# A change to a kernel

A Trainium2 kernel in raw Bass. Each change is traced through the code before it is run; then its result is given, and at the end why.

## The inputs

From the reference program:

~~~python
D_MODEL = 2048
BATCH = 1
SEQ = 256
DEPTH = 1
HEAD_DIM = 128
MIX_WIDTH = D_MODEL
A_HEADS = MIX_WIDTH // (2 * HEAD_DIM)
B_HEADS = MIX_WIDTH // (2 * HEAD_DIM)
A_WIDTH = A_HEADS * HEAD_DIM
B_WIDTH = B_HEADS * HEAD_DIM
DIFF_DIM = HEAD_DIM // 2
IN_WIDTH = 3 * A_WIDTH + 3 * B_WIDTH
DILATED_CONFIGS = ((128, 1), (512, 4), (2048, 16))
ROPE_THETA = 500000.0
ROPE_FRACTION = 4
D_FF = ((-(-8 * D_MODEL // 3) + 255) // 256) * 256
Q_BLOCK = 128
RMS_EPS = 1e-6
SUBLN_EPS = 1e-5
NEG_INF = -1e30
RET_HEADS = 4
RET_HEAD_DIM = 256
RET_WIDTH = RET_HEADS * RET_HEAD_DIM
RET_CHUNK = 128
RET_ROPE_THETA = 10000.0
MOBA_HEADS = 8
MOBA_HEAD_DIM = 128
MOBA_WIDTH = MOBA_HEADS * MOBA_HEAD_DIM
MOBA_BLOCK = 256
MOBA_TOPK = 3
MOBA_Q_CHUNK = 64
ROT_DIM = MOBA_HEAD_DIM // 4
D_FF_2 = 5632
CONV_WIDTH = 3
EPS = 1e-6
IN_SIZES = (RET_WIDTH, RET_WIDTH, RET_WIDTH, RET_WIDTH,
            MOBA_WIDTH, MOBA_WIDTH, MOBA_WIDTH,
            D_MODEL, D_MODEL)
def setup_inputs(seed=0):
    out = dict(first_inputs(seed))
    for name, value in second_inputs(seed + 1).items():
        if name != "x":
            out[name + "_2"] = value
    return out
def setup_inputs(seed=0):
    import zlib
    import numpy as np
    out = dict(_drawn_inputs(seed))
    spreads = {}
    factors = {'lambda_qk': 8.0,
     'subln': 3.861,
     'norm_ffn': 3.301,
     'ret_norm_w_2': 3.313,
     'conv_b_2': 8.0}
    for name, (base, spread) in spreads.items():
        noise = np.random.default_rng([zlib.crc32(name.encode()), seed]).standard_normal(out[name].shape)
        drawn = base * np.exp(spread * noise) if base else spread * noise
        out[name] = __import__('jax').numpy.asarray(drawn.astype(out[name].dtype))
    for name, factor in factors.items():
        out[name] = (out[name] * factor).astype(out[name].dtype)
    return out
~~~

## The kernel

This version passes the check below. Parts that the changes do not touch are left out, as marked.

~~~python
from collections import namedtuple
from contextlib import ExitStack
import numpy as np
import concourse.bass as bass
from concourse import mybir
from concourse.alu_op_type import AluOpType as ALU
F32 = mybir.dt.float32
F32R = mybir.dt.float32r
ACT = mybir.ActivationFunctionType
AX_X = mybir.AxisListType.X
P = 128
S = 256
TOK = S // P
D = 2048
KD = D // P
N = 512
C = 4
Q = D // N
FF = 5632
NF = FF // N
HD = 128
RD = 256
RING = 4
# ... lines 24 to 26 left out
QKV_COL = {"A": (0, 1024, 2048), "B": (3072, 4096, 5120),
           "R": (0, 1024, 2048, 3072), "M": (4096, 5120, 6144)}
GR_COL, GM_COL = 7168, 9216
KIND = "AABBRRMM"
HEADS = [2 if k == "R" else 4 for k in KIND]
HEAD0 = [sum(HEADS[:r]) for r in range(len(KIND))]
ORDER = "P1 P3 P5 G2 U2 P6 U3 P7 G3 P2 P4 D0 D1 D2 D3".split()
# ... lines 34 to 45 stand in the diff
    return ORDER
def tiles_of(*letters, n=Q):
    return [f"{c}{j}" for c in letters for j in range(n)]
def round_order(r):
# ... lines 50 to 59 stand in the diff
              (("round", 2), round_order(2)), (("round", 3), round_order(3))]
    stages += [(("down", i), tiles_of("D")) for i in range(1, 4)]
    def ffn(which):
        return ([((f"ffn{which}", 0), tiles_of("a", "b"))] +
                [((f"ffn{which}", i), order_of(which, i)) for i in range(1, NF)] +
                [((f"ffn{which}", NF), tiles_of("D"))])
    stages += ffn(1) + [(("round", r), round_order(r)) for r in range(4, 8)]
    stages += [(("merge", n), merge_order(n)) for n in range(Q)] + [(("merge", Q), tiles_of("D"))] + ffn(2)
    return stages
PROGRAM = program()
STAGE_T, STEP = {}, {}
STEPS = 0
for stage_, names_ in PROGRAM:
    STAGE_T[stage_] = STEPS
    for name_ in names_:
        STEP[stage_, name_] = STEPS
        STEPS += 1
ROUND_T = [STAGE_T["round", r] for r in range(8)]
DOWN_T = [STAGE_T["down", i] for i in range(4)]
MERGE_T = [STAGE_T["merge", n] for n in range(Q + 1)]
FFN1_T, FFN1_DOWN_T = STAGE_T["ffn1", 0], STAGE_T["ffn1", NF]
FFN2_T, FFN2_DOWN_T = STAGE_T["ffn2", 0], STAGE_T["ffn2", NF]
# ... lines 82 to 88 stand in the diff
def s_phase(stage):
    if stage[0] == "round" and stage[1] < 4:
        return "rounds1"
    return stage[0] if stage[0] in ("ffn1", "ffn2") else "rounds2"
def turn_steps(r):
    if r in UNIT_ROUNDS and KIND[r] != "R":
        return STEP[("round", r), "v0"], STEP[("round", r), "v2"]
    if r in UNIT_ROUNDS:
# ... lines 97 to 123 stand in the diff
N_GAINS = 89
def keys_of(kind, qt):
    return (qt + 1) * P if kind == "M" else S
Load = namedtuple("Load", "weight row col slot release")
Step = namedtuple("Step", "slot count")
Sum = namedtuple("Sum", "count slot other other_count made")
def plan_weights():
    loads, steps, sums, more_free = [], [], {}, {}
    free = [-1] * RAW_SLOTS
    count = [0] * RAW_SLOTS
    def load(weight, row, col, release, slots=RING):
        slot = min(range(slots), key=lambda k: free[k])
# ... lines 136 to 141 left out
    def project(weight, cols):
        for col in cols:
            for j in range(Q):
                tile(weight, j * N, col)
    def down(weight, row):
        for n in range(Q):
            tile(weight, row, n * N)
    def with_products(order, a_weight, a_col, b_weight, b_col, down_weight=None, down_row=0, slots=RING):
        b = len(steps)
        at = {name: b + k for k, name in enumerate(order)}
        where = {"B11": (a_weight, 0, a_col), "B12": (b_weight, 0, b_col),
                 "B21": (a_weight, N, a_col), "B22": (b_weight, N, b_col),
# ... lines 154 to 160 stand in the diff
        def need(name):
            if name not in here:
                here[name] = load(*where[name], release.get(name, at.get(name)), slots)
            return here[name]
        for name in order:
            if name in T_FORMS:
                mine, other = need(T_FORMS[name][0]), need(T_FORMS[name][1])
                sums[at[name]] = Sum(len(sums) + 1, mine.slot, other.slot, other.count, made[name])
                steps.append(Step(mine.slot, None))
            else:
                steps.append(need(RAW_FORMS.get(name, name)))
    def ffn(which, down_weight, a_weight, a_col, b_weight, b_col):
        free[RING:] = [len(steps) + 9] * (RAW_SLOTS - RING)
        project(a_weight, [a_col])
        project(b_weight, [b_col])
        for i in range(1, NF):
            with_products(order_of(which, i), a_weight, a_col + i * N, b_weight, b_col + i * N, down_weight,
                          (i - 1) * N, RAW_SLOTS)
        more_free[which] = max(free[RING:])
        down(down_weight, (NF - 1) * N)
    def block_round(r, weight):
        cols = [c + r % 2 * N for c in QKV_COL[KIND[r]]]
        if r not in UNIT_ROUNDS:
# ... lines 184 to 192 stand in the diff
        if r == 1:
            down("w_out", 0)
    for i in range(1, 4):
        down("w_out", i * N)
    ffn(1, "w_down", "w_gate", 0, "w_up", 0)
    for r in range(4, 8):
# ... lines 199 to 205 stand in the diff
        for weight in ("w_ret_up_2", "w_moba_up_2"):
            for j in range(2):
                tile(weight, j * N, n * N)
        if n:
# ... lines 210 to 214 left out
def plan_pairs():
    count = [0, 0]
    pairs = {}
    def group(key, pair):
        pairs[key] = pair, count[pair]
        count[pair] += 1
    def alternate(keys, first=0):
        for k, key in enumerate(keys):
            group(key, (first + k) % 2)
    def ffn(which, first):
        alternate([(f"ffn{which}", 0, "a"), (f"ffn{which}", 0, "b")], first)
        for i in range(1, NF):
# ... lines 227 to 235 stand in the diff
            groups = 4 if KIND[r] == "R" else 3
            alternate([(*stage, g) for g in range(groups)], first)
# ... lines 238 to 263 stand in the diff
            alternate([("merge_down", n - 1, m) for m in range(Q)], 1 - last)
    alternate([("merge_down", Q - 1, m) for m in range(Q)], 1 - last)
    ffn(2, 1 - last)
    return pairs
def plan_misc_banks():
    used = [0] * 4
    before = {}
    def piece(key, banks):
        before[key] = {b: used[b] for b in banks}
# ... lines 273 to 293 left out
    def steps(t0, t1):
# ... lines 295 to 325 left out
def build(nc, ins, out):
# ... lines 327 to 332 left out
    w_hi = place("w_hi", [P, RING, C, N], F32R, base + 32 * KB)
    w_lo = place("w_lo", [P, RING, C, N], F32R, base + 64 * KB)
    x = place("x", [P, TOK, D], F32, base + 96 * KB)
    xt_hi = place("xt_hi", [P, KD, S], F32R, base + 112 * KB)
    xt_lo = place("xt_lo", [P, KD, S], F32R, base + 128 * KB)
# ... lines 338 to 345 left out
    v1 = place("v1", [P, TOK, N], F32, ph + 28 * KB + shift)
# ... lines 347 to 361 left out
    hid = place("hid", [P, TOK, N], F32, ph + 12 * KB)
# ... lines 363 to 372 left out
    v2 = place("v2", [P, TOK, N], F32, ph + 28 * KB)
# ... lines 374 to 400 left out
    h2_last_hi = place("h2_last_hi", [P, C, S], F32R, ph + 24 * KB)
    h2_last_lo = place("h2_last_lo", [P, C, S], F32R, ph + 28 * KB)
    at = ph + 75 * KB
# ... lines 404 to 417 left out
    rstd = small("rstd", 6, TOK)
# ... lines 419 to 430 left out
    assert at <= 229344
    lq = ybuf[:, 0, 0:256].rearrange("p (a b) -> p a b", a=4)
    acc = ctx.enter_context(nc.psum_tensor("acc", [P, 2, TOK, N], F32))
    misc = ctx.enter_context(nc.psum_tensor("misc", [P, 4, N], F32))
    def sem(name):
        return ctx.enter_context(nc.semaphore(name))
# ... lines 437 to 442 stand in the diff
    x_loaded = [sem(f"x_loaded{q}") for q in range(Q)]
    ident_loaded = sem("ident_loaded")
    gains_loaded = sem("gains_loaded")
    ropes_loaded = sem("ropes_loaded")
# ... lines 447 to 453 left out
    last_down_read = sem("last_down_read")
# ... lines 455 to 500 left out
    p7_copied = sem("p7_copied")
# ... lines 502 to 507 left out
    before = plan_misc_banks()
    loads, steps, sums, more_free = plan_weights()
    pairs = plan_pairs()
    def raw_tile(slot):
        return raw[:, slot] if slot < RING else raw_more[:, slot - RING]
    def pair_of(key):
        return pairs[key][0]
    def group_read(eng, key):
        pair, count = pairs[key]
        eng.wait_ge(pair_read[pair], count + 1)
    def bank_read(eng, key, b):
        eng.wait_ge(drained[b], before[key][b] + 1)
    def nth(stage):
        return SUM_STAGES.index(stage) + 1
    def s_done(stage):
        return S_PHASES.index(s_phase(stage)) + 1
    def unit_keys(stage):
        u = UNITS[stage]
        return (*stage, u.a_group), (*stage, u.b_group)
    def x_quarter(eng, stage, q):
        group_read(eng, {1: ("down", 3, q), 2: ("ffn1_down", NF - 1, q), 4: ("merge_down", Q - 1, q),
# ... lines 529 to 536 stand in the diff
            return sig_moba, sig_ret
        if KIND[r] == "R":
            return ret_g, v2
        return (stage1_k, stage1) if r < 4 else (stage2_k, stage2)
    def tile_of(w, row, col):
# ... lines 542 to 544 left out
    block = ctx.enter_context(nc.Block())
    @block.sync
    def _(sp):
# ... lines 548 to 552 left out
        for k, ld in enumerate(loads):
            if k < RING:
                load_x(k)
            if ld.release >= 0:
                sp.wait_ge(lo_ready, ld.release + 1)
            sp.dma_start(raw_tile(ld.slot), tile_of(ins[ld.weight][0], ld.row, ld.col)).then_inc(
                raw_ready[ld.slot], 16)
        orr = out.rearrange("b (a p) d -> a p (b d)", p=P)
        for tok in range(TOK):
            for q in range(Q):
                sp.wait_ge(out_act_ready if q < 2 else out_dve_ready, 2 * tok + q % 2 + 1)
                cols = slice(q * N, (q + 1) * N)
                sp.dma_start(orr[tok][:, cols], x[:, tok, cols]).then_inc(stored, 16)
        sp.wait_ge(stored, 16 * Q * TOK)
    @block.gpsimd
    def _(pool):
# ... lines 569 to 579 left out
        pool.wait_ge(lo_ready, more_free[1] + 1)
        load(decay[:], ins["decay"], tables2_loaded)
        load(rope_r[:], ins["rope_r"], tables2_loaded)
        load(causal[:], ins["causal"], tables2_loaded)
        pool.wait_ge(tile_used, STEP[("ffn2", NF - 1), "P4"] + 1)
        load(final_row[:], ins["final_norm_w_2"].partition_broadcast(P), row_loaded)
# ... lines 586 to 597 stand in the diff
                                     skip_group_check=shared)
                    end = nc.tensor.matmul(bank, lo[:, j, :], w_hi[:, t % RING, j, :], start=False,
                                           stop=last and j == C - 1, skip_group_check=shared)
            end.then_inc(signal, 1)
        def both(banks, a_hi, a_lo):
# ... lines 603 to 606 left out
        def pair_free(key):
            pair, count = pairs[key]
            if count:
                pe.wait_ge(pair_read[pair], count)
# ... lines 611 to 624 left out
        def xt_piece(phase, q):
            if phase == 0:
                pe.wait_ge(x_loaded[q], 16)
            else:
                x_quarter(pe, {1: 1, 2: 2, 3: 4}[phase], q)
            banks_free(("xt", phase, q))
            banks = (0, 1) if q % 2 == 0 else (2, 3)
            turn(x[:, :, q * N:(q + 1) * N], banks).then_inc(xt_turned, 1)
# ... lines 633 to 635 left out
        def attention(t):
            for r in range(8):
# ... lines 638 to 670 left out
                if 2 <= s < 6:
# ... lines 672 to 675 left out
                    for kt in range(TOK):
                        for qt in range(TOK):
                            if kt * P >= keys_of(KIND[r], qt):
                                continue
                            at = kt * S + (qt - kt if KIND[r] == "M" else qt) * P
# ... lines 681 to 683 left out
                if 0 <= s < 4:
# ... lines 685 to 690 left out
                    if KIND[r] == "B":
                        for c in range(2):
                            rows = slice(c * 64, (c + 1) * 64)
# ... lines 694 to 743 left out
        def small_pieces(t):
            attention(t)
            stage_turn(t)
            if t in (0, 1):
                xt_piece(0, t + 2)
# ... lines 749 to 755 stand in the diff
            for j in range(tiles):
                if phase is not None:
# ... lines 758 to 764 stand in the diff
            for n in range(Q):
                key = (what, i, n)
                pair_free(key)
                products(t0 + n, both(pair_banks(pair_of(key)), a_hi, a_lo))
                if after:
                    after(t0 + n)
        first, second = slice(0, P), slice(P, S)
        def pair_step(t, name, n, forms, s_hi, s_lo, banks, opened, free):
# ... lines 773 to 799 left out
            else:
                cs = slice(0, C) if name == "P1" else slice(C, 2 * C)
                rows = second if name == "P4" else first
                hi, lo = xt_hi[:, cs, rows], xt_lo[:, cs, rows]
            products(t, [(banks[letter], hi, lo)], first=new, shared=True)
        def ffn_iteration(ffn, i, s_hi, s_lo, ready, after):
            stage = (f"ffn{ffn}", i)
            sums_key, misc_key = (*stage, "sums"), (f"sums{ffn}", i)
            alpha, epsilon = pair_banks(pair_of(sums_key))
            beta, gamma, zeta = (misc[:, b, :] for b in range(3))
            banks = {"alpha": alpha, "beta": beta, "gamma": gamma, "zeta": zeta, "epsilon": epsilon}
# ... lines 811 to 814 left out
            for k, name in enumerate(order_of(ffn, i)):
                t = STEP[stage, name]
                if name[0] == "D":
                    key = (f"ffn{ffn}_down", i - 1, int(name[1]))
# ... lines 819 to 825 left out
        def pair_of_columns(stage, after):
            a_key, b_key = unit_keys(stage)
            bank = UNITS[stage].bank
            beta, gamma = pair_banks(pair_of(a_key))
            zeta, epsilon = pair_banks(pair_of(b_key))
            banks = {"alpha": misc[:, bank, :], "beta": beta, "gamma": gamma, "zeta": zeta, "epsilon": epsilon}
# ... lines 832 to 849 stand in the diff
                    project(ROUND_T[r] + 4 * g, ("round", r, g), 2 if r == 4 and g == 0 else None, after=after)
                pair_of_columns(("round", r), after)
            else:
                pair_of_columns(("round", r), after)
                project(STEP[("round", r), "v0"], ("round", r, 2), after=after)
# ... lines 855 to 873 left out
        def hid_turn(i):
            pe.wait_ge(hid_ready, i + 1)
            banks_free(("ffn1", i))
            turn(hid, (0, 1)).then_inc(hid_turned, 1)
# ... lines 878 to 880 left out
        def ffn1_after(i):
            def after(k, name):
# ... lines 883 to 892 left out
        down(FFN1_DOWN_T, "ffn1_down", NF - 1, ht_last_hi, ht_last_lo,
             after=lambda t: xt_piece(2, t - ROUND_T[4] + 3) if t > ROUND_T[4] - 4 else None)
# ... lines 895 to 910 left out
        def merge(n, after):
# ... lines 912 to 917 left out
            project(STEP[stage, "y0"], ("merge", n, 2), a=(ot_hi, ot_lo), tiles=2, after=after,
                    wait=None if n else ret_ready)
            project(STEP[stage, "z0"], ("merge", n, 3), a=(mt_o_hi, mt_o_lo), tiles=2, after=after,
                    wait=None if n else moba_ready)
# ... lines 922 to 925 left out
        def merge_down(t, n, after=None, a=(mg_hi, mg_lo)):
# ... lines 927 to 929 left out
        def merge_after(n):
            def after(t):
# ... lines 932 to 959 left out
        def ffn2_after(i):
            def after(k, name):
# ... lines 962 to 967 left out
            return after
        project(FFN2_T, ("ffn2", 0, "a"), 3, after=small_pieces)
        project(FFN2_T + 4, ("ffn2", 0, "b"), after=lambda t: ua_turn(0) if t == FFN2_T + 4 else None)
        for i in range(1, NF):
            ffn_iteration(2, i, s2_hi, s2_lo, h2_is_ready, ffn2_after(i))
# ... lines 973 to 984 stand in the diff
        def split(t):
            if t >= STEPS:
                return
            if t in sums:
# ... lines 989 to 994 stand in the diff
        def copy(dst, src, scale=1.0, func=ACT.Copy, **kw):
            return nc.scalar.activation(dst, src, func, scale=scale, **kw)
        def read_group(t, key, dst, scales, func=ACT.Copy):
            pair = pair_of(key)
            act.wait_ge(tile_used, t + 1)
            copy(dst[:, 0, :], acc[:, pair, 0, :], scales[:, 0:1], func)
            copy(dst[:, 1, :], acc[:, pair, 1, :], scales[:, 1:2], func).then_inc(pair_read[pair], 1)
        def s_hi_piece(phase, dst, src):
            act.wait_ge(s_sum_ready, S_PHASES.index(phase) + 1)
            copy(dst[:], src[:]).then_inc(s_hi_done, 1)
        def xt_hi_piece(phase, q):
            act.wait_ge(xt_turned, 4 * phase + q + 1)
            gain = {0: gains[:, G_ATTN1:], 1: gains[:, G_FFN1:], 2: gain2[:, :], 3: gains[:, G_FFN2:]}[phase]
            banks = (0, 1) if q % 2 == 0 else (2, 3)
# ... lines 1009 to 1127 left out
        def pair_read_by_act(t, name, n, scale, banks, dst_a, dst_b, a_free, b_free):
            alpha, epsilon = banks
            if name == "P1":
                act.wait_ge(tile_used, t + 1)
                a_free()
                copy(dst_a[:, 0, :], alpha, scale[:, 0:1]).then_inc(p1_copied, 1)
            if name == "P5":
                act.wait_ge(tile_used, t + 1)
                b_free()
                copy(dst_b[:, 0, :], epsilon, scale[:, 0:1]).then_inc(p5_copied, 1)
            if name == "P7":
                act.wait_ge(tile_used, t + 1)
                copy(dst_a[:, 1, :], alpha, scale[:, 1:2]).then_inc(p7_copied, 1)
# ... lines 1141 to 1228 left out
        def products_read(ffn, i, t, name, dst_a, dst_b):
            stage = (f"ffn{ffn}", i)
            pair_read_by_act(t, name, nth(stage), rstd[:, 1 if ffn == 1 else 4, :],
                             pair_tiles((*stage, "sums")), dst_a, dst_b,
                             lambda: act.wait_ge(hid_ready if ffn == 1 else ua_turned, i),
                             lambda: act.wait_ge(hid_turned if ffn == 1 else ub_turned, i))
# ... lines 1235 to 1334 left out
        def last_tap(i, half, dst):
            act.wait_ge((ua_turned, ub_turned)[half], i + 1)
            for j in range(C):
                col = i * C + (half * FF // P + j)
                src = misc[:, 2 * half + j // 2, (j % 2) * S:(j % 2 + 1) * S]
                end = nc.scalar.activation(dst[:, j, :], src, ACT.Identity, bias=taps[:, 3, bass.ds(col, 1)],
                                           scale=taps[:, 2, bass.ds(col, 1)])
# ... lines 1342 to 1389 left out
        for tok in range(TOK):
            for q in range(Q):
                act.wait_ge(last_down_read, Q * tok + q + 1)
# ... lines 1393 to 1397 left out
            for q in range(2):
                xs = x[:, tok, q * N:(q + 1) * N]
                copy(xs, xs, rstd[:, 5, tok:tok + 1]).then_inc(out_act_ready, 1)
    @block.vector
    def _(dve):
# ... lines 1403 to 1407 left out
        def weight_sum(t):
            dve.wait_ge(raw_ready[sums[t].other], sums[t].other_count)
            mine = raw_tile(sums[t].slot)
            nc.vector.tensor_tensor(mine, raw_tile(sums[t].other), mine, ALU.subtract).then_inc(sum_ready, 1)
        def split(t):
            for later in (t + 1, t + 2):
                if later in sums and sums[later].made == t:
                    weight_sum(later)
            if t >= STEPS:
# ... lines 1417 to 1423 stand in the diff
            if gain is None:
                return nc.vector.tensor_tensor(dst, src, hi.bitcast(F32), ALU.subtract)
            return nc.vector.scalar_tensor_tensor(out=dst, in0=src, scalar=gain, in1=hi.bitcast(F32),
                                                  op0=ALU.mult, op1=ALU.subtract)
        def xt_lo_piece(phase, q):
            gain = {0: gains[:, G_ATTN1:], 1: gains[:, G_FFN1:], 2: gain2[:, :], 3: gains[:, G_FFN2:]}[phase]
            banks = (0, 1) if q % 2 == 0 else (2, 3)
            for j in range(C):
                if j % 2 == 0:
                    dve.wait_ge(xt_hi_done, 2 * (4 * phase + q) + j // 2 + 1)
                c = C * q + j
                end = minus_hi(xt_lo[:, c, :], misc[:, banks[j // 2], (j % 2) * S:(j % 2 + 1) * S],
# ... lines 1436 to 1442 stand in the diff
                                                      op0=ALU.mult, op1=ALU.add)
            def done(ins_, letter):
                if letter in read:
                    ins_.then_inc(read[letter], 1)
            if name == "P6":
# ... lines 1448 to 1467 stand in the diff
        def pair_of_columns(t):
            if t not in UNIT_STEP:
                return
            stage, name = UNIT_STEP[t]
            scale = rstd[:, 0, :] if stage[0] == "round" and stage[1] < 4 else rstd[:, 3, :]
            a_key, b_key = unit_keys(stage)
# ... lines 1474 to 1481 stand in the diff
                for b in (0, 1) if q % 2 == 0 else (2, 3):
                    bank_read(dve, ("xt", xt_phase, q), b)
            link(nc.vector.tensor_tensor(a_all[:], xt_hi[:, 0:2 * C, :].bitcast(F32), xt_lo[:, 0:2 * C, :].bitcast(F32),
                                         ALU.add))
# ... lines 1486 to 1490 left out
            nc.vector.tensor_tensor(dst[:, 3], a12, dst[:, 1], ALU.subtract).then_inc(s_sum_ready, 1)
        def s_lo_piece(phase, lo, hi, src):
            dve.wait_ge(s_hi_done, S_PHASES.index(phase) + 1)
            nc.vector.tensor_tensor(lo[:], src[:], hi[:].bitcast(F32), ALU.subtract).then_inc(s_lo_done, 1)
        def add_group(t, key):
            pair, n = pair_of(key), key[-1]
            dve.wait_ge(tile_used, t + 1)
            xs = x[:, :, n * N:(n + 1) * N]
            nc.vector.tensor_tensor(xs, acc[:, pair], xs, ALU.add).then_inc(pair_read[pair], 1)
        def gain_quarter(q):
            for tok in range(TOK):
                xs = x[:, tok, q * N:(q + 1) * N]
                end = nc.vector.tensor_tensor(xs, xs, final_row[:, q * N:(q + 1) * N], ALU.mult)
            end.then_inc(x_gained, 1)
        def variance(zn):
# ... lines 1506 to 1512 left out
            nc.vector.tensor_scalar(var[:, zn, :], var[:, zn, :], 1.0 / D, 1e-6, ALU.mult,
                                    ALU.add).then_inc(var_ready, 1)
        def inverse(zn):
            dve.wait_ge(sd_ready, zn + 1)
            if zn != 3:
                nc.vector.reciprocal(rstd[:, zn, :], sd[:, zn, :]).then_inc(rstd_ready, 1)
# ... lines 1519 to 1522 left out
        def rope(r, j):
# ... lines 1524 to 1531 left out
            xs = st[:, :, :].rearrange("p a (h d) -> p a h d", h=nh)
# ... lines 1533 to 1542 left out
            nc.vector.tensor_tensor(xs[:, :, :, 0:rot], xs[:, :, :, 0:rot], tmp[:, :, :, :],
                                    ALU.add).then_inc(stage_roped, 1)
        def attention(t):
            for r in range(8):
# ... lines 1547 to 1549 left out
                if KIND[r] == "R":
# ... lines 1551 to 1559 left out
                    if s == 2:
                        dve.wait_ge(ysq_done, 2 + 4 * (r - 3))
                        nc.vector.tensor_scalar(hvar[:, 0:4], hsum[:, 0:4], 1.0 / RD, 1e-6, ALU.mult,
                                                ALU.add).then_inc(hvar_ready, 1)
                    if s == 4:
                        dve.wait_ge(hsd_ready, r - 1)
                        link(nc.vector.reciprocal(hrs[:, 0:4], hsd[:, 0:4]))
                        if r in UNIT_ROUNDS:
                            dve.wait_ge(ret_gate_done, [q for q in UNIT_ROUNDS if KIND[q] == "R"].index(r) + 1)
# ... lines 1569 to 1652 left out
                if KIND[r] != "B" and 3 <= s < 7:
                    h = s - 3
                    dve.wait_ge(yhi_done, HEAD0[r] + h + 1 - (12 if r > 5 else 0))
                    if r < 4:
                        slot = r % Y_SLOTS
# ... lines 1658 to 1662 left out
                if KIND[r] == "B" and s == 6:
# ... lines 1664 to 1667 left out
                    nc.vector.tensor_scalar(hvar[:, :], hvar[:, :], 1.0 / HD, 1e-5, ALU.mult,
                                            ALU.add).then_inc(hvar_ready, 1)
# ... lines 1670 to 1674 left out
                if KIND[r] == "B" and s == 8:
                    slot = r % Y_SLOTS
                    for b in range(2):
                        dve.wait_ge(out_hi_done, 2 * (r - 2) + b + 1)
                        minus_hi(yt_lo[:, slot, 2 * b:2 * b + 2, :],
                                 misc[:, 2 + b, :].rearrange("p (a b) -> p a b", a=2),
                                 yt_hi[:, slot, 2 * b:2 * b + 2, :], sub8[:, 0:1]).then_inc(drained[2 + b], 1)
        def projections(t):
# ... lines 1683 to 1689 stand in the diff
                        rope(r, j)
                    if t == turn_steps(r)[j]:
                        dve.wait_ge(stage_turned, 2 * r + j + 1)
                        dst = (qt1, kt1)[j] if r < 4 else (qt2, kt2)[j]
# ... lines 1694 to 1703 left out
        def start(t):
            if t == 2:
# ... lines 1706 to 1708 left out
                nc.vector.tensor_reduce(lams[:, 0:2], lq[:, 0:4:2, :], AX_X, ALU.add).then_inc(lam_sums_ready, 1)
# ... lines 1710 to 1743 left out
            if ROUNDS_1 and t == 4:
                s_sums("rounds1", 0, a_sum_early, sa_sum)
            if ROUNDS_1 and t == 6:
                s_lo_piece("rounds1", sa_lo, sa_hi, sa_sum)
        def gated(t):
            group_read(dve, ("ffn1", 0, "a"))
            dve.wait_ge(tile_used, t + 1)
            for tok in range(TOK):
                end = nc.vector.scalar_tensor_tensor(out=hid[:, tok, :], in0=acc[:, 1, tok, :],
                                                     scalar=rstd[:, 1, tok:tok + 1], in1=gate[:, tok, :],
                                                     op0=ALU.mult, op1=ALU.mult)
            end.then_inc(pair_read[1], 1)
            group_read(dve, ("ffn1", 0, "b"))
            dve.sem_inc(hid_ready, 1)
        def results_read(ffn, i, t, name, dst_a, dst_b):
            stage = (f"ffn{ffn}", i)
            alpha, epsilon = pair_tiles((*stage, "sums"))
# ... lines 1761 to 1767 stand in the diff
            dve.wait_ge(silu_gate_done, 2 * i)
            nc.vector.tensor_tensor(hid[:], hid[:], gate[:], ALU.mult).then_inc(hid_ready, 1)
        def hid_lo(i, hi=ht_hi, lo=ht_lo):
            for b in range(2):
# ... lines 1772 to 1835 left out
        def merge_pieces(n, t, name):
            for j, (last_tile, sig) in enumerate((("y1", sig_ret), ("z1", sig_moba))):
                if name != last_tile:
                    continue
                if n in UNIT_MERGES:
                    dve.wait_ge(sigmoid_done, 2 * UNIT_MERGES.index(n) + j + 1)
# ... lines 1842 to 1844 left out
                pair = pair_of(("merge", n, 2 + j))
                for tok in range(TOK):
                    end = nc.vector.tensor_tensor(sig[:, tok, :], acc[:, pair, tok, :], sig[:, tok, :], ALU.mult)
                end.then_inc(pair_read[pair], 1)
            if name == "z1":
                group_read(dve, ("merge", n, 3))
                nc.vector.tensor_tensor(sig_moba[:], sig_moba[:], sig_ret[:], ALU.add).then_inc(merged_ready, 1)
# ... lines 1852 to 1904 left out
        def product_lo(i, hi=h2_hi, lo=h2_lo):
            dve.wait_ge(h2_hi_done, i + 1)
            nc.vector.tensor_tensor(lo[:], conv_a[:], hi[:].bitcast(F32), ALU.subtract).then_inc(h2_ready, 1)
# ... lines 1908 to 1944 left out
        def gain_of_last(tok, q):
            dve.wait_ge(sumsq_done, 40 + Q * tok + q + 1)
            xs = x[:, tok, q * N:(q + 1) * N]
            nc.vector.tensor_tensor(xs, xs, final_row[:, q * N:(q + 1) * N], ALU.mult).then_inc(x_gained, 1)
        split(FFN2_DOWN_T + LEAD)
        dve.wait_ge(row_loaded, 32)
        for tok in range(TOK):
# ... lines 1952 to 1958 stand in the diff
            dve.wait_ge(sumsq_done, 40 + Q * (tok + 1))
            link(nc.vector.tensor_reduce(var[:, 5, one], sumsq[:, 5, tok], AX_X, ALU.add))
            nc.vector.tensor_scalar(var[:, 5, one], var[:, 5, one], 1.0 / D, 1e-6, ALU.mult,
                                    ALU.add).then_inc(var_ready, 1)
            dve.wait_ge(sd_ready, 6 + tok)
            nc.vector.reciprocal(rstd[:, 5, one], sd[:, 5, one]).then_inc(rstd_ready, 1)
            dve.wait_ge(rstd_ready, 6 + tok)
            dve.wait_ge(x_gained, Q + 3 * tok + 3)
            xs = x[:, tok, 2 * N:3 * N]
            nc.vector.tensor_scalar(xs, xs, rstd[:, 5, one], None, ALU.mult).then_inc(out_dve_ready, 1)
            xs = x[:, tok, 3 * N:]
# ... lines 1970 to 2000 left out
def kernel(**inputs):
# ... lines 2002 to 2005 left out
    rows = [inputs[n].reshape(-1, P) for n in
# ... lines 2007 to 2017 left out
~~~

## The check

Each version is built for the chip and then run in the instruction-level simulator with its race detector on. The run must end, and the outputs must be finite and agree with the reference within bounds. A version can fail by a data race, a semaphore race, a deadlock, NaN or inf, wrong values, a read of memory that it has not written, or a refusal by the build. The simulator fills memory that was never written with NaN and refuses most reads of bytes that still belong to an earlier tile.

## Change 1, to the kernel above

~~~diff
--- before.py
+++ after.py
@@ -34,12 +34,16 @@
 ORDER_FIRST1 = "P1 P3 P5 U2 P6 G2 U3 P7 G3 P2 P4 D0 D1 D2 D3".split()
 ORDER_FIRST2 = "P1 G2 P5 G3 P3 U2 P6 U3 P7 P2 P4 D0 D1 D2 D3".split()
 ORDER_PAIR = "P1 G2 P5 U2 P3 P6 U3 P7 G3 P2 P4".split()
+ORDER_PAIR_P3 = "P1 P3 P5 G2 P6 G3 P7 U2 U3 P2 P4".split()
 T_FORMS = {"P5": ("B11", "B12"), "P6": ("B11", "B22"), "P7": ("B12", "B22"), "P4": ("B11", "B21")}
 RAW_FORMS = {"P1": "B11", "P3": "B22", "P2": "B21"}
 S_FORMS = {"P5": 0, "P6": 1, "P7": 2, "P3": 3}
 RAW_SLOTS = 6
 UNIT_ROUNDS = (1, 2, 4, 5, 6, 7)
 UNIT_MERGES = (1, 2, 3)
+P3_ROUNDS = (1, 7)
+def pair_order(stage):
+    return ORDER_PAIR_P3 if stage[0] == "round" and stage[1] in P3_ROUNDS else ORDER_PAIR
 def order_of(ffn, i):
     if i == 1:
         return ORDER_FIRST1 if ffn == 1 else ORDER_FIRST2
@@ -50,10 +54,10 @@
     if r not in UNIT_ROUNDS:
         return tiles_of(*("qkvg" if KIND[r] == "R" else "qkv"))
     if KIND[r] == "R":
-        return tiles_of("q", "k") + ORDER_PAIR
-    return ORDER_PAIR + tiles_of("v")
+        return tiles_of("q", "k") + pair_order(("round", r))
+    return pair_order(("round", r)) + tiles_of("v")
 def merge_order(n):
-    gates = ORDER_PAIR if n in UNIT_MERGES else tiles_of("r", "m")
+    gates = pair_order(("merge", n)) if n in UNIT_MERGES else tiles_of("r", "m")
     return gates + tiles_of("y", "z", n=2) + (tiles_of("D") if n else [])
 def program():
     stages = [(("round", 0), round_order(0)), (("round", 1), round_order(1)), (("down", 0), tiles_of("D")),
@@ -82,7 +86,14 @@
 Unit = namedtuple("Unit", "b_group a_group bank")
 UNITS = {("round", r): Unit(2, 3, 2) if KIND[r] == "R" else Unit(0, 1, 1) for r in UNIT_ROUNDS}
 UNITS.update({("merge", n): Unit(0, 1, 2) for n in UNIT_MERGES})
-UNIT_STEP = {STEP[stage_, name_]: (stage_, name_) for stage_ in UNITS for name_ in ORDER_PAIR}
+def complete(order):
+    parts = {"zeta": ("P3", "U2", "U3", "P6"), "epsilon": ("P5", "U2", "U3", "P7"),
+             "beta": ("G2", "G3", "P2"), "gamma": ("G2", "G3", "P4", "P7")}
+    done = {}
+    for block, names in parts.items():
+        done.setdefault(max(names, key=order.index), []).append(block)
+    return done
+UNIT_STEP = {STEP[stage_, name_]: (stage_, name_) for stage_ in UNITS for name_ in pair_order(stage_)}
 SUM_STAGES = [stage_ for stage_, names_ in PROGRAM if "P1" in names_]
 ROUNDS_1 = [r for r in UNIT_ROUNDS if r < 4]
 S_PHASES = (["rounds1"] if ROUNDS_1 else []) + ["ffn1", "rounds2", "ffn2"]
@@ -97,27 +108,29 @@
         return ROUND_T[r] + 6, STEP[("round", r), "U2"]
     return ROUND_T[r] + 6, ROUND_T[r] + 9
 def attention_steps():
-    wide = [ORDER_PAIR.index(name) for name in ("G2", "P3", "U3", "G3")] + [11, 12, 13]
-    def early(t0, unit, n):
-        return [t0 + k for k in (wide if unit else range(n))][:n]
-    steps = {0: early(ROUND_T[1], 1 in UNIT_ROUNDS, 7),
-             1: [DOWN_T[0] + k for k in range(4)] + early(ROUND_T[2], 2 in UNIT_ROUNDS, 3),
-             2: early(ROUND_T[3], 3 in UNIT_ROUNDS, 9),
+    def early(r, n):
+        t0 = ROUND_T[r]
+        if r not in UNIT_ROUNDS or KIND[r] == "R":
+            return [t0 + k for k in range(n)]
+        names = ("P3", "P6", "G3", "U2", "P2", "v0", "v1") if r in P3_ROUNDS else ("G2", "P3", "U3", "G3", "v0", "v1", "v2")
+        return [STEP[("round", r), name] for name in names][:n]
+    steps = {0: early(1, 7),
+             1: [DOWN_T[0] + k for k in range(4)] + early(2, 3),
+             2: early(3, 9),
              3: [ROUND_T[3] + 10 + k for k in range(9)],
-             6: early(ROUND_T[7], 7 in UNIT_ROUNDS, 7),
-             7: early(MERGE_T[0], 0 in UNIT_MERGES, 7)}
+             6: early(7, 7),
+             7: [MERGE_T[0] + k for k in range(7)]}
     for r in (4, 5):
         if r in UNIT_ROUNDS:
-            steps[r] = [STEP[("round", r), name] for name in ("U3", "G3", "P4")]
-            steps[r] += early(ROUND_T[r + 1], r == 5 and 6 in UNIT_ROUNDS, 3)
+            steps[r] = [STEP[("round", r), name] for name in ("U3", "G3", "P4")] + early(r + 1, 3)
         else:
-            steps[r] = [ROUND_T[r] + 12 + k for k in range(4)]
-            steps[r] += early(ROUND_T[r + 1], r == 5 and 6 in UNIT_ROUNDS, 2)
+            steps[r] = [ROUND_T[r] + 12 + k for k in range(4)] + early(r + 1, 2)
     return {(r, t): s for r, ts in steps.items() for s, t in enumerate(ts)}
 ATTENTION_STEP = attention_steps()
 def attention_part(r, t):
     return ATTENTION_STEP.get((r, t), -9)
 WARM_UP = 14
+FIRST = 2
 DMA_SCRATCH = 1024
 Y_SLOTS = 2
 G_ATTN1, G_FFN1, G_ATTN2, G_FFN2, G_FINAL, G_RET, G_SUBLN = 0, 16, 32, 48, 64, 80, 88
@@ -154,7 +167,7 @@
                  "G2": (a_weight, 2 * N, a_col), "G3": (a_weight, 3 * N, a_col),
                  "U2": (b_weight, 2 * N, b_col), "U3": (b_weight, 3 * N, b_col)}
         where.update({f"D{n}": (down_weight, down_row, n * N) for n in range(Q)})
-        made = {name: at[name] - (2 if order is ORDER_PAIR and name in ("P7", "P4") else 1) for name in T_FORMS}
+        made = {name: at[name] - (2 if len(order) == len(ORDER_PAIR) and name in ("P7", "P4") else 1) for name in T_FORMS}
         release = {"B11": at["P4"], "B12": at["P7"], "B22": max(at["P3"], made["P6"], made["P7"]),
                    "B21": max(at["P2"], made["P4"])}
         here = {}
@@ -184,9 +197,9 @@
             project(weight, cols)
         elif KIND[r] == "R":
             project(weight, cols[:2])
-            with_products(ORDER_PAIR, weight, cols[3], weight, cols[2])
+            with_products(pair_order(("round", r)), weight, cols[3], weight, cols[2])
         else:
-            with_products(ORDER_PAIR, weight, cols[1], weight, cols[0])
+            with_products(pair_order(("round", r)), weight, cols[1], weight, cols[0])
             project(weight, cols[2:])
     for r in range(4):
         block_round(r, "w_in")
@@ -199,7 +212,7 @@
         block_round(r, "w_in_2")
     for n in range(Q):
         if n in UNIT_MERGES:
-            with_products(ORDER_PAIR, "w_in_2", n * N + GM_COL, "w_in_2", n * N + GR_COL)
+            with_products(pair_order(("merge", n)), "w_in_2", n * N + GM_COL, "w_in_2", n * N + GR_COL)
         else:
             project("w_in_2", [n * N + GR_COL])
             project("w_in_2", [n * N + GM_COL])
@@ -227,9 +240,11 @@
             group((f"ffn{which}", i, "sums"), first)
             alternate([(f"ffn{which}_down", i - 1, n) for n in range(Q)], first)
         alternate([(f"ffn{which}_down", NF - 1, n) for n in range(Q)], first)
-    def unit(stage, a_pair):
+    def unit(stage, first):
+        a_pair = 1 - first if pair_order(stage) is ORDER_PAIR_P3 else first
         group((*stage, UNITS[stage].a_group), a_pair)
         group((*stage, UNITS[stage].b_group), 1 - a_pair)
+        return a_pair
     def next_pair(stage, first):
         r = stage[1]
         if stage not in UNITS:
@@ -238,26 +253,23 @@
             return (first + groups - 1) % 2
         if KIND[r] == "R":
             alternate([(*stage, g) for g in range(2)], first)
-            unit(stage, first)
-            return first
-        unit(stage, first)
-        group((*stage, 2), 1 - first)
-        return 1 - first
+            return unit(stage, first)
+        last = unit(stage, first)
+        group((*stage, 2), 1 - last)
+        return 1 - last
     last = 1
     for r in range(4):
         last = next_pair(("round", r), 1 - last)
         for i in {1: (0,), 3: (1, 2, 3)}.get(r, ()):
             alternate([("down", i, n) for n in range(Q)], 1 - last)
-    assert last == 1
-    ffn(1, 0)
+    ffn(1, 1 - last)
     for r in range(4, 8):
         last = next_pair(("round", r), 1 - last)
     for n in range(Q):
         first = 1 - last
         if n in UNIT_MERGES:
-            unit(("merge", n), first)
-            alternate([("merge", n, 2), ("merge", n, 3)], 1 - first)
-            last = first
+            last = unit(("merge", n), first)
+            alternate([("merge", n, 2), ("merge", n, 3)], 1 - last)
         else:
             alternate([("merge", n, j) for j in range(4)], first)
         if n:
@@ -437,6 +449,8 @@
     raw_ready = [sem(f"raw_ready{i}") for i in range(RAW_SLOTS)]
     hi_ready = sem("hi_ready")
     lo_ready = sem("lo_ready")
+    first_hi_ready = sem("first_hi_ready")
+    first_lo_ready = sem("first_lo_ready")
     tile_used = sem("tile_used")
     pair_read = [sem("pair0_read"), sem("pair1_read")]
     drained = [sem(f"misc{b}_drained") for b in range(4)]
@@ -529,8 +543,8 @@
                          5: ("ffn2_down", NF - 1, q)}[stage])
     def pair_tiles(key):
         return [acc[:, pair_of(key), tok, :] for tok in range(TOK)]
-    def last_bank(n):
-        return acc[:, pair_of(("ffn2_down", NF - 1, n)), n // 2, :]
+    def last_bank(tok, n):
+        return misc[:, n, :] if tok == 0 else acc[:, pair_of(("ffn2_down", NF - 1, n)), n // 2, :]
     def pair_results(stage):
         kind, r = stage
         if kind == "merge":
@@ -586,12 +600,15 @@
     @block.tensor
     def _(pe):
         def products(t, parts, first=True, last=True, shared=False, between=None, signal=tile_used):
-            pe.wait_ge(lo_ready, t + 1)
+            if t >= FIRST:
+                pe.wait_ge(lo_ready, t + 1)
             firsts = first if isinstance(first, list) else [first] * len(parts)
             for (bank, hi, lo), first in zip(parts, firsts):
                 if between is not None and bank is parts[-1][0]:
                     between()
                 for j in range(C):
+                    if t < FIRST:
+                        pe.wait_ge(first_lo_ready, C * t + j + 1)
                     nc.tensor.matmul(bank, hi[:, j, :], w_hi[:, t % RING, j, :], start=first and j == 0, stop=False,
                                      skip_group_check=shared)
                     nc.tensor.matmul(bank, hi[:, j, :], w_lo[:, t % RING, j, :], start=False, stop=False,
@@ -749,7 +766,7 @@
             for phase, t_last in ((1, DOWN_T[3]), (3, MERGE_T[Q])):
                 if 1 <= t - t_last < 5:
                     xt_piece(phase, t - t_last - 1)
-        def project(t0, key, phase=None, a=(xt_hi, xt_lo), tiles=Q, after=None, wait=None):
+        def project(t0, key, phase=None, a=(xt_hi, xt_lo), tiles=Q, after=None, wait=None, between=None):
             pair_free(key)
             if wait:
                 wait()
@@ -758,7 +775,7 @@
                     xt_ready(phase, j)
                 cs = slice(C * j, C * (j + 1))
                 products(t0 + j, both(pair_banks(pair_of(key)), a[0][:, cs], a[1][:, cs]),
-                         first=j == 0, last=j == tiles - 1)
+                         first=j == 0, last=j == tiles - 1, between=between if j == 0 else None)
                 if after:
                     after(t0 + j)
         def down(t0, what, i, a_hi, a_lo, after=None):
@@ -832,18 +849,18 @@
             free = {"alpha": lambda: banks_free(("unit", stage)), "beta": lambda: pair_free(a_key),
                     "zeta": lambda: pair_free(b_key), "epsilon": lambda: pair_free(b_key)}
             opened = set()
-            for name in ORDER_PAIR:
+            for name in pair_order(stage):
                 t = STEP[stage, name]
                 pair_step(t, name, nth(stage), s_done(stage), sa_hi, sa_lo, banks, opened, free)
                 after(t)
         pe.wait_ge(ident_loaded, 16)
-        for q in range(2):
-            xt_piece(0, q)
+        xt_piece(0, 0)
         for _ in range(WARM_UP):
             nc.tensor.transpose(acc[:, 0, 0, 0:P], ident[:, :], ident[:, :])
         def block_round(r, phase, groups):
             for g in range(groups):
-                project(ROUND_T[r] + 4 * g, ("round", r, g), phase if g == 0 else None, after=small_pieces)
+                project(ROUND_T[r] + 4 * g, ("round", r, g), phase if g == 0 else None, after=small_pieces,
+                        between=(lambda: xt_piece(0, 1)) if (r, g) == (0, 0) else None)
         def unit_round(r, after):
             if KIND[r] == "R":
                 for g in range(2):
@@ -973,12 +990,12 @@
         h2_is_ready(NF - 1)
         for tok in range(TOK):
             for n in range(Q):
-                if tok == 0 and n < 2:
+                if tok == 0:
+                    bank_read(pe, ("ffn2a" if n < 2 else "ffn2b", NF - 1), n)
+                elif n < 2:
                     pair_free(("ffn2_down", NF - 1, n))
-                if tok == 1:
-                    pe.wait_ge(last_down_read, n + 1)
                 rows = slice(tok * P, (tok + 1) * P)
-                products(FFN2_DOWN_T + n, [(last_bank(n), h2_last_hi[:, :, rows], h2_last_lo[:, :, rows])],
+                products(FFN2_DOWN_T + n, [(last_bank(tok, n), h2_last_hi[:, :, rows], h2_last_lo[:, :, rows])],
                          signal=last_down_done)
     @block.scalar
     def _(act):
@@ -989,6 +1006,11 @@
                 act.wait_ge(sum_ready, sums[t].count)
             else:
                 act.wait_ge(raw_ready[steps[t].slot], steps[t].count)
+            if t < FIRST:
+                for j in range(C):
+                    nc.scalar.activation(w_hi[:, t, j], raw_tile(steps[t].slot)[:, j], ACT.Copy).then_inc(
+                        first_hi_ready, 1)
+                return
             if t >= RING:
                 act.wait_ge(tile_used, t - RING + 1)
             nc.scalar.activation(w_hi[:, t % RING], raw_tile(steps[t].slot), ACT.Copy).then_inc(hi_ready, 1)
@@ -1417,7 +1439,15 @@
                 return
             if t not in sums:
                 dve.wait_ge(raw_ready[steps[t].slot], steps[t].count)
-            dve.wait_ge(hi_ready, t + 1)
+            if t < FIRST:
+                for j in range(C):
+                    dve.wait_ge(first_hi_ready, C * t + j + 1)
+                    nc.vector.tensor_tensor(w_lo[:, t, j], raw_tile(steps[t].slot)[:, j], w_hi[:, t, j].bitcast(F32),
+                                            ALU.subtract).then_inc(first_lo_ready, 1)
+                dve.wait_ge(first_lo_ready, C * (t + 1))
+                dve.sem_inc(lo_ready, 1)
+                return
+            dve.wait_ge(hi_ready, t + 1 - FIRST)
             nc.vector.tensor_tensor(w_lo[:, t % RING], raw_tile(steps[t].slot), w_hi[:, t % RING].bitcast(F32),
                                     ALU.subtract).then_inc(lo_ready, 1)
         def minus_hi(dst, src, hi, gain=None):
@@ -1436,7 +1466,7 @@
                                xt_hi[:, c, :], gain[:, c:c + 1])
                 if j % 2:
                     end.then_inc(drained[banks[j // 2]], 1)
-        def pair_read_by_dve(t, name, n, scale, banks, dst_a, dst_b, read):
+        def pair_read_by_dve(t, name, order, n, scale, banks, dst_a, dst_b, read):
             alpha, beta, gamma, zeta, epsilon = banks
             def plus(dst, bank, tok):
                 return nc.vector.scalar_tensor_tensor(out=dst, in0=bank, scalar=scale[:, tok:tok + 1], in1=dst,
@@ -1448,20 +1478,21 @@
                 dve.wait_ge(p5_copied, n)
                 dve.wait_ge(tile_used, t + 1)
                 plus(dst_b[:, 0, :], alpha, 0).then_inc(p6_added, 1)
-            if name == "U3":
+            blocks = complete(order).get(name, ())
+            if "zeta" in blocks:
                 dve.wait_ge(p6_added, n)
                 dve.wait_ge(tile_used, t + 1)
                 done(plus(dst_b[:, 0, :], zeta, 0), "zeta")
-            if name == "P7":
+            if "epsilon" in blocks:
                 dve.wait_ge(p7_copied, n)
                 dve.wait_ge(tile_used, t + 1)
                 done(nc.vector.scalar_tensor_tensor(out=dst_b[:, 1, :], in0=epsilon, scalar=scale[:, 1:2],
                                                     in1=dst_a[:, 1, :], op0=ALU.mult, op1=ALU.add), "epsilon")
-            if name == "P2":
+            if "beta" in blocks:
                 dve.wait_ge(p1_copied, n)
                 dve.wait_ge(tile_used, t + 1)
                 done(plus(dst_a[:, 0, :], beta, 0), "beta")
-            if name == "P4":
+            if "gamma" in blocks:
                 dve.wait_ge(p7_copied, n)
                 dve.wait_ge(tile_used, t + 1)
                 done(plus(dst_a[:, 1, :], gamma, 1), "gamma")
@@ -1474,8 +1505,9 @@
             bank = UNITS[stage].bank
             banks = (misc[:, bank, :], *pair_tiles(a_key), *pair_tiles(b_key))
             read = {"epsilon": pair_read[pair_of(b_key)], "gamma": pair_read[pair_of(a_key)]}
-            pair_read_by_dve(t, name, nth(stage), scale, banks, *pair_results(stage), read)
+            pair_read_by_dve(t, name, pair_order(stage), nth(stage), scale, banks, *pair_results(stage), read)
             if name == "P7":
+                dve.wait_ge(p7_copied, nth(stage))
                 dve.sem_inc(drained[bank], 1)
         def s_sums(phase, xt_phase, a_all, dst):
             for q in range(2):
@@ -1683,7 +1715,7 @@
             for r in range(8):
                 for j in range(2):
                     if ("round", r) in UNITS and KIND[r] != "R":
-                        roped = STEP[("round", r), ("P7", "P4")[j]]
+                        roped = STEP[("round", r), ("U3" if r in P3_ROUNDS else "P7", "P4")[j]]
                     else:
                         roped = ROUND_T[r] + 4 * j + 3
                     if t == roped:
@@ -1761,7 +1793,8 @@
             banks = (alpha, misc[:, 0, :], misc[:, 1, :], misc[:, 2, :], epsilon)
             read = {"zeta": drained[2], "epsilon": pair_read[pair_of((*stage, "sums"))], "beta": drained[0],
                     "gamma": drained[1]}
-            pair_read_by_dve(t, name, nth(stage), rstd[:, 1 if ffn == 1 else 4, :], banks, dst_a, dst_b, read)
+            pair_read_by_dve(t, name, order_of(ffn, i), nth(stage), rstd[:, 1 if ffn == 1 else 4, :], banks, dst_a, dst_b,
+                             read)
         def gated_sums(i):
             bank_read(dve, ("sums1", i), 2)
             group_read(dve, ("ffn1", i, "sums"))
@@ -1952,7 +1985,7 @@
             for n in range(Q):
                 dve.wait_ge(last_down_done, Q * tok + n + 1)
                 xs = x[:, tok, n * N:(n + 1) * N]
-                nc.vector.tensor_tensor(xs, last_bank(n), xs, ALU.add).then_inc(last_down_read, 1)
+                nc.vector.tensor_tensor(xs, last_bank(tok, n), xs, ALU.add).then_inc(last_down_read, 1)
                 if n > 0:
                     gain_of_last(tok, n - 1)
             one = slice(tok, tok + 1)
~~~

### Trace

1. The diff in order.
 - `ORDER_PAIR_P3`, `P3_ROUNDS = (1, 7)` and `pair_order`: step order of rounds 1 and 7.
 - `complete(order)`: the step at which zeta, epsilon, beta and gamma are read.
 - `attention_steps`: steps of the attention pieces.
 - `made`: selected by order length.
 - `plan_pairs`: `unit` picks `a_pair` and returns it; `assert last == 1` becomes `ffn(1, 1 - last)`.
 - `first_hi_ready`, `first_lo_ready`: tiles 0 and 1 split in four chunks each.
 - `last_bank(tok, n)`: misc banks 0 to 3 for tok 0.
 - `between`: moves `xt_piece(0, 1)` into the first product.
 - DVE: `pair_read_by_dve` driven by `complete`, a `p7_copied` wait before `drained[bank]`, and the rope step at U3.

2. Order P1 P3 P5 G2 P6 G3 P7 U2 U3 P2 P4 (0 to 10). Are the weight sums in order? `made` gives P5 at 1, P6 at 3, P7 at 4, P4 at 8. DVE `split(t)` looks at t+1 and t+2, so every sum is found, and the counts rise in that order. B22 is released at max(1, 3, 4) = 4. `weight_sum(6)` reads B22 inside `split(4)` before the `lo_ready` increment, so the reload follows that read. B12 is released at 6, B21 at 9, B11 at 10. The loads take G3 after 3, U2 after 4, U3 after 5, B21 after 6; B21 is wanted at 8. The weight plan holds.

3. `complete`. ORDER_PAIR: zeta at U3 (6), epsilon at P7 (7), beta at P2, gamma at P4, as the removed names had it. The three FFN orders also give U3, P7, P2, P4. ORDER_PAIR_P3: U2 is 7 and U3 is 8, so zeta and epsilon both fall at U3. Zeta is read first; epsilon's increment of `pair_read` comes after it on the same strict FIFO queue, and P7 has been copied (`dve.wait_ge(p7_copied, n)`). The waits inside `pair_step` are among the lines left out.

4. First tiles. ACT increments `first_hi_ready` to 1..8 and DVE waits for C*t+j+1, the same numbers. `first_lo_ready` reaches 4, then 8. DVE waits for C*(t+1) before `sem_inc(lo_ready, 1)`, so t = 2 keeps `lo_ready` 3. `hi_ready` is now `t + 1 - FIRST`, which is 1 at t = 2. The counts agree. The position of `xt_hi_piece(0, 1)` relative to `split(0)` on ACT is in lines left out, so `between` cannot be followed fully.

5. Last down. Tok 0 uses misc banks 0..3, after `bank_read` of "ffn2a"/"ffn2b". Tok 1 uses acc with n // 2 choosing the half; n = 0, 1 call `pair_free`, and n = 2, 3 share those pairs. DVE reads through the same `last_bank(tok, n)`. The names match on both sides.

6. `plan_pairs`, run by hand. Start: last = 1.
 - Round 0 (not a unit): first 0, groups at 0, 1, 0; last = (0+3-1)%2 = 0.
 - Round 1: first 1. Formerly a_pair 1, b 0, v 0, last 0. Now a_pair = 1-1 = 0, b 1, v at 1-0 = 1, last = 1.
 - `("down", 0, n)`: four groups from 0, ending at 1; last is left as it is.
 - Round 2 (ORDER_PAIR): first 0, a 0, b 1, v 1, last 1. Formerly last was 0.
 - Round 3 (not a unit): first 0, groups 0, 1, 0, last 0. Formerly first 1, last 1, which met the removed assertion.
 - Twelve down groups: even, from 1.
 So `ffn(1, 1 - last)` is `ffn(1, 1)`: `("ffn1", 0, "a")` lies in pair 1 and `("ffn1", 0, "b")` in pair 0. Before, it was a in 0 and b in 1.

7. Does any reader fix these pairs as constants? `add_group`, `read_group` and `pair_tiles` go through `pair_of`. `gated` does not:
 `in0=acc[:, 1, tok, :]` and `end.then_inc(pair_read[1], 1)`.
 It is the reader of group b: it waits for a's read, then `tile_used` at t + 1, multiplies, and then calls `group_read(dve, ("ffn1", 0, "b"))`. The diff leaves it alone. In the new plan acc pair 1 is group a, which ACT has already read.

8. Who may write pair 1 while `gated` reads it? `group((f"ffn{which}", i, "sums"), first)` puts ffn1 iteration 1's alpha and epsilon in pair 1. Let k be a's count in pair 1; sums has k + 1. `pair_free` waits for `pair_read[1]` >= k + 1, which the read of a satisfies, and `gated` itself waits for that same value before it starts. Thus the printed guard of P1 does not cover the DVE read. After the last b tile PE goes from FFN1_T+7 to P1 at FFN1_T+8, writing alpha = acc[:, 1, 0, :], while DVE wakes on that last tile's `tile_used` and reads acc[:, 1, 0, :].

9. Is there another order between the two? P1 needs `lo_ready` for FFN1_T+8, and splits run LEAD tiles ahead, so that is not tied to the end of `gated`. `hid_ready` comes only after the read, but P1's operands are `xt_hi` and `xt_lo`, not hid. Lines 811 to 814, which supply the free lambdas, are left out; nothing printed orders them after `gated`. The Trainium skill says that a TensorE write and a VectorE read of one bank and quadrant at once raise `PSUM_COLLISION`, and that engines order only through semaphores. The two accesses are unordered.

10. What follows? `group_read(dve, ("ffn1", 0, "b"))` waits on `pair_read[0]` for b's count + 1. The only increment for b was to come from `gated`, and it went to `pair_read[1]`. The later pair 0 groups in this FFN are down groups that PE cannot open before that same increment. DVE would stop there, `hid_ready` would never rise, and the kernel would hang, had the race not come first. The values in hid would be wrong besides.

11. Remaining places. Rope at "U3" for r in (1, 7) matches the completion of dst_b in step 3. Pair counts in rounds and merges go through `pairs`, so the flipped parity is harmless there.

12. Forecast: the flipped parity meets the constant 1 in `gated`. The first consequence in time is the DVE read of acc pair 1 against PE's P1 of ffn1 iteration 1, with no order between them; the certain hang on `pair_read[0]` comes just behind it. A race report is expected first, with deadlock the near alternative if unseen waits hold P1 back.

Verdict before the run: it fails with a data race (chance of passing: 4 in 100).

### Result

The version failed with a data race.

~~~text
PsumBankConflict: PSUM bank conflict (core 0): DVE READ(acc) and the earlier PE WRITE(acc) both use PSUM bank 2, partitions 0-31, and nothing orders them: the earlier instruction is PE instruction #2034 and engine DVE is only synchronized with PE instructions through #2022.
Prior Instruction I-3429 :  PE Matmult out=[dt.float32@acc_set+1024:[[2048, 128], [1, 512]]] in=[dt.float32r@w_hi_50_set+5632:[[8192, 128], [1, 512]], dt.float32r@xt_lo_54_set+768:[[4096, 128], [1, 128]]] start_tensor_calc=False stop_tensor_calc=True tile_size=(128, 128) tile_position=(0, 0)  update:S[tile_used]++1
Current Instruction I-17415 : DVE TensorScalarPtr wait:S[tile_used]>=78 out=[dt.float32@hid_77_set:[[1024, 128], [1, 512]]] in=[dt.float32@acc_set+1024:[[2048, 128], [1, 512]], dt.float32@rstd_125_set+2:[[12, 128], [1, 1]], dt.float32@gate_76_set:[[1024, 128], [1, 512]]] op0=AluOpType.mult reverse0=False op1=AluOpType.mult reverse1=False apply_transpose=False is_tensor_scalar_addr=False is_scalar_tensor_tensor=True is_tensor_tensor_scan=False negate_second_output=False 
~~~

## Trying a fix

Steps 6 to 8 and 10 found this: the DVE read at `tile_used` >= 78 is `gated`, still fixed on `acc[:, 1]` (offset 1024, bank 2), against P1's write of step 78. `gated` needs group b's planned pair for both the read and the `pair_read` increment; no other printed reader fixes it.

~~~diff
--- before.py
+++ after.py
@@ -1779,11 +1779,12 @@
                 s_lo_piece("rounds1", sa_lo, sa_hi, sa_sum)
         def gated(t):
+            pair = pair_of(("ffn1", 0, "b"))
             group_read(dve, ("ffn1", 0, "a"))
             dve.wait_ge(tile_used, t + 1)
             for tok in range(TOK):
-                end = nc.vector.scalar_tensor_tensor(out=hid[:, tok, :], in0=acc[:, 1, tok, :],
+                end = nc.vector.scalar_tensor_tensor(out=hid[:, tok, :], in0=acc[:, pair, tok, :],
                                                      scalar=rstd[:, 1, tok:tok + 1], in1=gate[:, tok, :],
                                                      op0=ALU.mult, op1=ALU.mult)
-            end.then_inc(pair_read[1], 1)
+            end.then_inc(pair_read[pair], 1)
             group_read(dve, ("ffn1", 0, "b"))
             dve.sem_inc(hid_ready, 1)
~~~

Group b now lies, is read and is counted in pair 0, while P1 of the next iteration writes pair 1, whose earlier group a has been read. The increment matches the closing `group_read`, so the hang goes too. By the plan, pairs return to their old parity in round 7. The remaining risk is a fixed pair in a left-out line, or a fault of the new order in round 7 or of the last down, none of which the first run reached. Chance of passing: 83 in 100.

The patched version passed the check.

The run confirms that the read and its counter now follow the plan, and that the new order of round 7 and the changed last down pass in the simulator; the patched version was not run on a chip. The patch cures the fault: it adds no wait and gives up no part of the change. The read and the increment were not tested apart. The printed lines show no other place to mend.

## Why change 1 failed

The deciding rule is the Trainium skill's page on PSUM: a TensorE write and a VectorE read of one bank and quadrant need an order, and here nothing supplied one. A chip would be harmed: a collision there corrupts data, and the operand is the wrong group anyway. Before the change, `ffn(1, 0)` put group b in pair 1, where `gated` read it, and `assert last == 1` held the plan to that parity.

The trace in hindsight. The forecast of the trace was right. Steps 6 to 8 decided it, and they hold. Steps 3, 4, 8 and 9 rested partly on left-out lines; the guard that step 8 calls printed is `pair_free`, whose definition is printed but whose call for P1 is not. For step 9 the message settles the doubt: no unseen wait ordered P1 after `gated`. The doubts of steps 3 and 4 close in the simulator by the patched version. The hang of step 10 follows from the printed counts but did not show, since the run stopped at the race; the patched version does not have it. The new attention steps were named in step 1 but never traced, and the patched version keeps them.

To carry over. When a change alters a planned alternation of PSUM pairs or drops an assertion on its parity, check every reader and every read counter for an index written as a constant instead of taken from the plan.
